# Modulated transformer block: attention, mLSTM and feed-forward by fast block products

A Trainium2 kernel in Tile, and a series of changes to it. Each change is traced through the code, then its result is given.

The kernel normalises and modulates the tokens, runs attention and mLSTM branches with gates, and then a feed-forward layer; three column ranges `TILES` of 352 tokens cover 1024 prompt and 32 sample tokens. In the projections and the feed-forward layer each fp32 operand is split into a high and a low part, and `PASSES` takes three matmuls per product on the tensor engine. Most weights are fetched through the `wraw` pool and split into `wsp` tiles by `Weights`, while `Side` steps generators such as `early_forms` and `late_forms` between matmuls. The feed-forward layer builds sums of activation blocks in `FORMS`: the early ones in `room` slots and `h2`, the late ones in `spots` and in new `x2` tiles that replace the `xq` tiles. Slot releases and tracked dependences on tiles and PSUM banks order the engines.

## The inputs

The reference program's inputs, by name, type and shape:

~~~text
x_prompt: float32 [1, 1024, 1024]
x_sample: float32 [1, 32, 1024]
cache_k: float32 [1, 1, 128, 8, 64]
cache_v: float32 [1, 1, 128, 8, 64]
state_conv: float32 [1, 1, 3, 1024]
state_C: float32 [1, 1, 4, 128, 128]
state_n: float32 [1, 1, 4, 128]
state_m: float32 [1, 1, 4]
c_prompt: float32 [1, 1024]
c_sample: float32 [1, 1024]
w_ada: float32 [1, 1024, 6144]
b_ada: float32 [1, 6144]
g_mix: float32 [1, 1024]
w_in: float32 [1, 1024, 5640]
b_if: float32 [1, 8]
conv_w: float32 [1, 4, 1024]
conv_b: float32 [1, 1024]
rel_bias: float32 [1, 8, 320]
mh_gain: float32 [1, 512]
w_br_att: float32 [1, 512, 1024]
w_br_mlstm: float32 [1, 512, 1024]
w_out: float32 [1, 1024, 1024]
g_ffn: float32 [1, 1024]
w_gate_up: float32 [1, 1024, 5632]
w_down: float32 [1, 2816, 1024]
g_final: float32 [1024]
~~~

## The kernel

This version passes the check below. Parts that the changes do not touch are left out, as marked.

~~~python
from contextlib import ExitStack
import concourse.bass as bass
import concourse.tile as tile
from concourse import mybir
from concourse.masks import make_identity
from concourse._compat import with_exitstack
F32 = mybir.dt.float32
F32R = mybir.dt.float32r
BF16 = mybir.dt.bfloat16
AF = mybir.ActivationFunctionType
ALU = mybir.AluOpType
ENG = mybir.EngineType
PSUM = bass.MemoryType.PSUM
DRAM = bass.MemoryType.DRAM
P = 128
D = 1024
S = 1024
TS = 32
T = S + TS
NT = 352
TILES = [(0, NT), (NT, 2 * NT), (2 * NT, 3 * NT)]
KD = D // P
H = 8
DH = 64
MH = 4
DFF = 2816
NF = DFF // P
EPS = 1e-6
BIG = 1e30
WIN = 640
FLEN = 767
NB = 9
NC = NB * MH
QA, KA, VA, QM, KM, VM, OM, GT, GA, GM = 0, 512, 1024, 1536, 2048, 2560, 3072, 3584, 3592, 4616
R_ADA, R_GMIX, R_GFFN, R_GAIN, R_CW, R_CB, R_C = 0, 48, 56, 64, 68, 100, 108
PASSES = ((0, 0), (1, 0), (0, 1))
ROWS = ((slice(0, DH), slice(DH, P)), (slice(DH, P), slice(0, DH)))
def col_segments(lo, hi):
    out = []
    if lo < S:
        out.append((0, lo, min(hi, S)))
    if hi > S:
        out.append((1, max(lo, S), hi))
    return out
class Weights:
    def __init__(self):
        self.blocks = []
        self.loaded = self.split_n = self.done = 0
        self.ahead = 2
        self.hold = None
    def add(self, block):
        self.blocks.append(block)
    def advance(self):
# ... lines 54 to 57 left out
        while True:
# ... lines 59 to 69 left out
            else:
                return
    def load(self, n):
        while self.loaded < n:
            x = self.blocks[self.loaded]
            x[3] = x[0]()
            self.loaded += 1
    def use(self, w):
        self.advance()
        assert any(w is x for x in self.blocks[self.done:self.split_n])
        return w[3]
    def used(self, w):
        w[2] -= 1
class Side:
    def __init__(self):
        self.jobs = []
        self.later = []
    def start(self, gen, steps, ticks, delay=0):
        job = [gen, steps / ticks, -delay * steps / ticks]
        self.jobs.append(job)
        return job
    def step(self, job):
        try:
            next(job[0])
            return True
        except StopIteration:
            self.jobs.remove(job)
            return False
    def tick(self):
        for job in list(self.jobs):
            job[2] += job[1]
            while job[2] >= 1.0 and job in self.jobs:
                job[2] -= 1.0
                self.step(job)
    def drain(self, job):
        while job in self.jobs:
            self.step(job)
    def flush(self, n=1 << 30):
        while self.later and n:
            self.later.pop(0)()
            n -= 1
# ... lines 111 to 120 left out
):
# ... lines 122 to 127 left out
    cp = ctx.enter_context(tc.tile_pool(name="const", bufs=1))
    slots = ctx.enter_context(tc.tile_pool(name="slots", bufs=16))
    wraw = ctx.enter_context(tc.tile_pool(name="wraw", bufs=3))
    wsp = ctx.enter_context(tc.tile_pool(name="wsp", bufs=4))
    tmp = ctx.enter_context(tc.tile_pool(name="tmp", bufs=4))
    dr = ctx.enter_context(tc.tile_pool(name="scratch", bufs=1, space=DRAM))
    mm_cm = tc.tile_pool(name="mm", bufs=3, space=PSUM)
    mm = mm_cm.__enter__()
    ps_cm = tc.tile_pool(name="ps", bufs=1, space=PSUM)
# ... lines 137 to 140 left out
    def nm(s):
        uid[0] += 1
        return f"{s}_{uid[0]}"
    def slot(shape, dt=F32):
        return slots.tile(shape, dt, tag="s", name=nm("s"))
    def tmpt(shape=(P, T), dt=F32):
        return tmp.tile(list(shape), dt, tag="t", name=nm("t"))
    def mmt():
        return mm.tile([P, 512], F32, tag="mm", name=nm("mm"))
    def ps_s():
        return ps.tile([P, 1024], F32, tag="S", name=nm("psS"))
    def ps_t():
        return ps.tile([P, 1024], F32, tag="PT", name=nm("psT"))
    def ps_v():
        return ps.tile([P, 512], F32, tag="pv", name=nm("psV"))
    def f(ap):
        return ap.bitcast(F32)
    side = Side()
    W = Weights()
    ident = cp.tile([P, P], F32, name="ident")
    make_identity(nc, ident)
    ones = cp.tile([P, 2], F32, name="ones")
    pool.memset(ones, 1.0)
    rows2 = cp.tile([P, 2], F32, name="rows2")
# ... lines 165 to 167 left out
    mhalf = cp.tile([P, 16], F32, name="mhalf")
# ... lines 169 to 171 left out
    def param_loads():
        for row, src in ((R_C, c_prompt), (R_C + 8, c_sample), (R_ADA, b_ada), (R_GMIX, g_mix), (R_GFFN, g_ffn),
                         (R_GAIN, mh_gain), (R_CB, conv_b)):
            act.dma_start(prow[row:row + src.shape[-1] // P], src.rearrange("o (r c) -> (o r) c", c=P))
        act.dma_start(prow[R_CW:R_CW + 32], conv_w.rearrange("o j (r c) -> (o j r) c", c=P))
# ... lines 177 to 185 left out
    NR = R_C + 16
    cols = cp.tile([P, NR], F32, name="cols")
    csil = cp.tile([P, KD, 2], F32, name="csil")
    cmix = cp.tile([P, 2, KD], F32, name="cmix")
    def param_cols():
        pt = ps_v()
        pe.transpose(pt[:, :NR], prow[:NR], ident[:NR, :NR])
        dve.tensor_copy(cols, pt[:, :NR])
        act.activation(csil, cols[:, R_C:R_C + 16].rearrange("p (c k) -> p k c", c=2), AF.Silu)
        for c in range(2):
            pool.tensor_copy(cmix[:DH, c], csil[:DH, :, c])
            pool.tensor_copy(cmix[DH:, c], csil[DH:, :, 1 - c])
    def bc2(ap):
        return ap.unsqueeze(1).to_broadcast([P, 2, KD])
    def bcast_cols(dst, col, widths, base):
        at, i = base, 0
        while i < len(widths):
            pt = mmt()
            o, start = 0, at
            while i < len(widths) and o + widths[i] <= 512:
                n = widths[i]
                pe.matmul(pt[:, o:o + n], col[:n, i:i + 1].to_broadcast([n, P]), ident[:n, :n],
                          start=True, stop=True)
                o += n
                i += 1
            act.activation(dst[:, start:start + o], pt[:, :o], AF.Copy)
            at += o
    ssq = cp.tile([P, NB], F32, name="ssq")
    pool.memset(ssq, 1.0)
    rstd = cp.tile([P, NB], F32, name="rstd")
    xres = dr.tile([KD, P, T], F32, name="xres")
    xTs, xns = [], []
    for j in range(KD):
        if j % 2 == 0:
            xT2 = slot([P, 2, T])
        xTs.append(xT2[:, j % 2])
    was = []
    def load_ada(n):
        while len(was) < n:
            wa = slot([P, 2048])
            sp.dma_start(wa, w_ada[len(was) * P:(len(was) + 1) * P, 0:2048])
            was.append(wa)
    load_ada(KD)
    def square_sum(i):
        n = P if i < 8 else TS
        src = xtok[i] if i < 8 else xsm
        junk = tmpt((P, D), BF16)
        dve.tensor_tensor_reduce(junk[:n], src, src, 1.0, 0.0, ALU.mult, ALU.add, ssq[:n, i:i + 1])
    def x_transposes(g, j):
        pt = mmt()
        for i in range(4):
            pe.transpose(pt[:, i * P:(i + 1) * P], xtok[g * 4 + i][:, j * P:(j + 1) * P], ident)
        act.activation(xTs[j][:, g * 512:(g + 1) * 512], pt, AF.Copy)
    for g in range(2):
        for i in range(4):
# ... lines 241 to 246 left out
    for j0 in range(0, KD, 4):
# ... lines 248 to 250 left out
        for j in range(j0, j0 + 4):
            act.activation(xTs[j][:, S:T], pt[:, (j - j0) * TS:(j - j0 + 1) * TS], AF.Copy)
    pool.tensor_scalar(ssq, ssq, 1.0 / D, EPS, op0=ALU.mult, op1=ALU.add)
    pool.tensor_tensor(rstd, ssq, mhalf[:, :NB], op=ALU.pow)
    RB = tmpt()
    psA = [ps_s(), ps_t()]
    NV = 7
    acv = [tmpt((P, NV * P)) for _ in range(2)]
    def first_ada():
        W.load(3)
        for k in range(KD):
            c = csil[:, k].unsqueeze(1).to_broadcast([P, DH, 2])
            for b in (*range(8, 16), *range(NV, 8)):
                out = psA[b // 8][:, (b % 8) * P:(b % 8 + 1) * P]
                pe.matmul(out.rearrange("p (r c) -> p r c", c=2), was[k][:, b * P:(b + 1) * P], c,
                          start=(k == 0 and b in (NV, 8, 12)), stop=(k == KD - 1), skip_group_check=True)
            for c in range(2):
                if k == 0:
                    dve.tensor_scalar(acv[c], was[k][:, :NV * P], csil[:, k, c:c + 1], None, op0=ALU.mult)
                else:
                    dve.scalar_tensor_tensor(acv[c], was[k][:, :NV * P], csil[:, k, c:c + 1], acv[c],
                                             op0=ALU.mult, op1=ALU.add)
            if k == 0:
                bcast_cols(RB, rstd, [P] * 8 + [TS], 0)
    def row_sums(a, b):
        for b in range(a, b):
            for c in range(2):
                out = psA[0][:, b * P:(b + 1) * P].rearrange("p (r c) -> p r c", c=2)[:, :, c]
                pe.matmul(out, acv[c][:, b * P:(b + 1) * P], ones[:, 0:1].to_broadcast([P, DH]),
                          start=(b + c == 0), stop=True, skip_group_check=True)
    sh1 = cp.tile([P, 2, KD], F32, name="sh1")
    s1 = cp.tile([P, 2, KD], F32, name="s1")
    def first_mod(i, a=0, b=KD):
        x = (sh1, s1)[i][:, :, a:b]
        p3 = psA[i].rearrange("p (b r) -> p r b", r=P)
        o = R_ADA + 8 * i
        dve.tensor_tensor(x, p3[:, 0:2, a:b], cols[:, o + a:o + b].unsqueeze(1).to_broadcast([P, 2, b - a]),
                          op=ALU.add)
        if i:
            dve.scalar_tensor_tensor(s1, s1, 1.0, bc2(cols[:, R_GMIX:R_GMIX + 8]), op0=ALU.add, op1=ALU.mult)
    hs = []
    def scaled_x(j, lo=0, hi=T):
        if j % 2 == 0 and lo == 0:
            xn2 = slot([P, 2, T])
            xns.extend([xn2[:, 0], xn2[:, 1]])
        for c, a, b in col_segments(lo, hi):
            dve.scalar_tensor_tensor(xns[j][:, a:b], xTs[j][:, a:b], s1[:, c, j:j + 1], RB[:, a:b],
                                     op0=ALU.mult, op1=ALU.mult)
    def high_h(j, lo=0, hi=T):
        if lo == 0:
            hs.append(slot([P, 2, T], F32R))
        for c, a, b in col_segments(lo, hi):
            act.activation(hs[j][:, 0, a:b], xns[j][:, a:b], AF.Identity, bias=sh1[:, c, j:j + 1])
    def low_h(j, lo=0, hi=T):
        for c, a, b in col_segments(lo, hi):
            dve.scalar_tensor_tensor(hs[j][:, 1, a:b], xns[j][:, a:b], sh1[:, c, j:j + 1], f(hs[j][:, 0, a:b]),
                                     op0=ALU.add, op1=ALU.subtract)
    def first_h(j):
        if j:
            high_h(j)
            scaled_x(j + 1) if j + 1 < KD else None
            low_h(j)
            return
        for lo, hi in TILES:
            scaled_x(0, lo, hi)
            high_h(0, lo, hi)
        row_sums(2, NV)
        first_split(0)
        first_mod(0, 2)
        for lo, hi in TILES:
            low_h(0, lo, hi)
        scaled_x(1)
    def wsplit_tile():
        return wsp.tile([P, 2, 4, P], F32R, tag="wsp", name=nm("wsp"))
    def split_to(dst, src, eng=dve):
        act.activation(dst[:, 0], src, AF.Copy)
        eng.tensor_tensor(dst[:, 1], src, f(dst[:, 0]), op=ALU.subtract)
    def weight(parts, nk, uses=3, home=None):
        def load():
            raw = wraw.tile([P, KD, P], F32, tag="wraw", name=nm("wraw"))
            k = 0
            for src in parts:
                n = src.shape[0] // P
                sp.dma_start(raw[:, k:k + n], src.rearrange("(k p) c -> p k c", p=P))
                k += n
            return raw
        def split(raw):
            if home is slots:
                t = slot([P, 2, KD, P], F32R)
                wt = [t[:, :, :4], t[:, :, 4:]]
            else:
                wt = [wsplit_tile() for _ in range(0, nk, 4)]
            for i, t in enumerate(wt):
                n = min(4, nk - 4 * i)
                split_to(t[:, :, :n], raw[:, 4 * i:4 * i + n], pool if (W.done or home is slots) and not hm_n[1] else dve)
            return wt
        return [load, split, uses, None, 0 if home is slots else -(-nk // 4)]
    def unit(w, w0, xt, lo, hi, last=True):
        wt = W.use(w)
        pt = mmt()
        n = len(xt)
        for k in range(n):
            for q, (a, b) in enumerate(PASSES):
                pe.matmul(pt[:, :hi - lo], wt[(w0 + k) // 4][:, a, (w0 + k) % 4], xt[k][:, b, lo:hi],
                          start=(k == 0 and q == 0), stop=(k == n - 1 and q == 2))
            if k % 2 == 0 and k:
                side.flush(1)
            if k % 2 == 1:
                side.tick()
        if last:
            W.used(w)
        return pt[:, :hi - lo]
    first = {}
    first_ws = []
    def first_split(half):
        for w in W.blocks[:2]:
            if half == 0:
                first_ws.append(w[3])
                w[3] = [wsplit_tile(), wsplit_tile()]
        for w, raw in zip(W.blocks, first_ws):
            split_to(w[3][half], raw[:, 4 * half:4 * half + 4])
        W.split_n = 2
    def first_units(ws):
        for k in range(KD):
            first_h(k)
            if k == 0:
                S, PT = ps_s(), ps_t()
                pts = [[mmt() for _ in TILES], [S[:, :512], S[:, 512:], PT[:, :512]]]
                wts = [w[3] for w in ws]
            if k == 1:
                first_split(1)
                W.ahead = 3
            if k == 6:
                W.advance()
            order = [(i, q, t) for i in range(2) for q in PASSES for t in range(3)]
            if k == 0:
                order.sort(key=lambda x: x[1][1])
            if k == KD - 1:
                order.sort(key=lambda x: (x[0], x[2]))
            for i, (a, b), t in order:
                lo, hi = TILES[t]
                pe.matmul(pts[i][t][:, :hi - lo], wts[i][k // 4][:, a, k % 4], hs[k][:, b, lo:hi],
                          start=(k == 0 and a + b == 0), stop=(k == KD - 1 and b == 1))
        for w, pt in zip(ws, pts):
            first[id(w)] = [p[:, :hi - lo] for p, (lo, hi) in zip(pt, TILES)]
            for _ in TILES:
                W.used(w)
    def units(w):
        done = first.get(id(w))
        for t, (lo, hi) in enumerate(TILES):
            yield lo, hi, done[t] if done else unit(w, 0, hs, lo, hi)
    gp_cm = tc.tile_pool(name="gates", bufs=1)
    gp = gp_cm.__enter__()
    att_cm = tc.tile_pool(name="att", bufs=2)
    ap_ = att_cm.__enter__()
    ya_d = dr.tile([4, P, T], F32, name="ya_d")
    rb_d = dr.tile([H, P, FLEN], F32, name="rb_d")
    g_d = dr.tile([16, P, T], F32, name="g_d")
    m_d = dr.tile([NC, P], F32, name="m_d")
    def w_cols(c0, home=None):
        return weight([w_in[:, c0:c0 + P]], KD, 3, home)
    plan = []
    att_q, att_k, att_v, vst_t, kf_t, vf_t = {}, {}, {}, {}, {}, {}
    def k_block(hp):
        w = w_cols(KA + hp * P)
        def run():
            kt = att_k[hp] = slot([P, 2, T], F32R)
            kf = ap_.tile([P, T - 512], F32, tag="kf", name=nm("kf"), bufs=1)
            for lo, hi, pt in units(w):
                for hh, (u, v) in enumerate(ROWS):
                    act.activation(kt[u, hh, lo:hi], pt[u], AF.Copy)
                a = max(lo, 512)
                if a < hi:
                    act.activation(kf[:, a - 512:hi - 512], pt[:, a - lo:], AF.Copy)
                for hh, (u, v) in enumerate(ROWS):
                    dve.tensor_tensor(kt[v, hh, lo:hi], pt[u], f(kt[u, hh, lo:hi]), op=ALU.subtract)
            W.advance()
            side.later += [lambda: None, lambda: k_tail(hp, kf), lambda: sample_tail(kf[:, 512:], new_k_s, hp)]
        run.w = w
        return run
    def k_tail(hp, kf):
        pt = mmt()
        for i in range(4):
            pe.transpose(pt[:, i * P:(i + 1) * P], kf[:, i * P:(i + 1) * P], ident)
        put_tokens(pt, new_k_p, hp)
    def sample_tail(src, out, hp):
        pt = mmt()
        pe.transpose(pt[:TS, :P], src, ident)
        stg = ap_.tile([P, 4, P], F32, tag="stg", name=nm("stg"), bufs=2)
# ... lines 440 to 442 left out
    def put_tokens(pt, out, hp):
        stg = ap_.tile([P, 4, P], F32, tag="stg", name=nm("stg"), bufs=2)
        act.activation(stg, pt.rearrange("p (i c) -> p i c", i=4), AF.Copy)
        act.dma_start(out[0, 0].rearrange("(i p) h d -> p i (h d)", p=P)[:, :, hp * P:(hp + 1) * P], stg)
# ... lines 447 to 478 left out
    def v_sample(hp, vf):
        vst = vst_t[hp] = ap_.tile([TS, 2, 2, DH], F32R, tag="vst", name=nm("vst"))
        stg = sample_tail(vf[:, S:T], new_v_s, hp)
        split_heads(vst, stg.rearrange("p (h d) -> p h d", h=2), dve)
    def low_queries(hp, lo, hi):
        for hh, (u, v) in enumerate(ROWS):
            dve.tensor_tensor(q_low[0][u, hh, lo:hi], q_raw[hp][u, lo:hi], f(att_q[hp][u, hh, lo:hi]), op=ALU.subtract)
# ... lines 486 to 509 left out
        def run():
            raw = tmpt()
            for lo, hi in TILES:
                pt = unit(w, 0, hs, lo, hi)
                act.activation(raw[:, lo:hi], pt, AF.Copy)
            sp.dma_start(g_d[2 * j + g], raw)
# ... lines 516 to 520 left out
    def cache_loads():
        ckv = tmpt((P, 2, 512))
        sp.dma_start(ckv[:, 0], cache_k[0, 0].rearrange("t h d -> t (h d)"))
        sp.dma_start(ckv[:, 1], cache_v[0, 0].rearrange("t h d -> t (h d)"))
        sp.dma_start(rb_d, bass.AP(rel_row.tensor, rel_row.offset, [[FLEN, H], [0, P], [1, FLEN]]))
        return ckv
# ... lines 527 to 540 left out
    def rel_bias_tile(h):
        bt = ap_.tile([P, WIN], F32, tag="bias", name=nm("bias"))
# ... lines 543 to 547 left out
    def attention(hp):
# ... lines 549 to 557 left out
        def scores(it):
# ... lines 559 to 563 left out
            st = ap_.tile([P, WIN], F32, tag="st", name=nm("st"), bufs=3)
            mx = ap_.tile([P, 4], F32, tag="mx", name=nm("mx"), bufs=4)
# ... lines 566 to 588 left out
        def normalise(st, mx, n, w):
            dve.reciprocal(mx[:n, 3:4], mx[:n, 2:3])
            pool.tensor_scalar(st[:n, :w], st[:n, :w], mx[:n, 3:4], 1.0, op0=ALU.mult, op1=ALU.mult)
        def transposed(st, n, w):
            pT = ps_t()
            pv = ap_.tile([P, 2, WIN], F32R, tag="pT", name=nm("pT"))
# ... lines 595 to 605 left out
        def low_part(pT, pv, cuts):
            for m, a, b in cuts:
                dve.tensor_tensor(pv[:m, 1, a:b], pT[:m, a:b], f(pv[:m, 0, a:b]), op=ALU.subtract)
# ... lines 609 to 652 left out
    ATT_STEPS = 22
    GT9 = gp.tile([P, NB, 8], F32, name="gates9")
    bif = gp.tile([P, 8], F32, name="bif")
    scol = gp.tile([P, 24], F32, name="scol")
    vms = gp.tile([TS, 2, 2, P + 1], F32, name="vms")
    gw = gp.tile([P, 6, NC], F32, name="gw")
    gt = gp.tile([NC, 7, P], F32, name="gt")
    mrow = gp.tile([1, 4, NC], F32, name="mrow")
    mcol = gp.tile([NC, 2], F32, name="mcol")
    wc = gp.tile([P, 4, NC], F32, name="wc")
    ncv = gp.tile([P, 6, KD], F32, name="ncv")
    tri = gp.tile([P, P], F32, name="tri")
    maskbig = gp.tile([P, P], F32, name="maskbig")
# ... lines 666 to 668 left out
    def conv_state():
        sp.dma_start(tri[:24], state_conv[0, 0].rearrange("j (r c) -> (j r) c", c=P))
# ... lines 671 to 683 left out
    def vm_block(pr):
        wd = 256 + (8 if pr == 0 else 0)
        def load():
            raw = slot([P, KD, 264])
            sp.dma_start(raw[:, :, :256],
                         w_in[:, VM + pr * 256:VM + (pr + 1) * 256].rearrange("(k p) c -> p k c", p=P))
            if pr == 0:
                sp.dma_start(raw[:, :, 256:264], w_in[:, GT:GT + 8].rearrange("(k p) c -> p k c", p=P))
            return raw
        def split(raw):
            wh, wl = slot([P, KD, 264], F32R), slot([P, KD, 264], F32R)
            def piece(k):
                h, r = wh[:, k:k + 2, :wd], raw[:, k:k + 2, :wd]
                act.activation(h, r, AF.Copy)
                pool.tensor_tensor(wl[:, k:k + 2, :wd], r, f(h), op=ALU.subtract)
# ... lines 699 to 728 left out
    def gcol(i):
        return gw[:, i].rearrange("p (b h) -> p b h", b=NB)
# ... lines 731 to 864 left out
    def mlstm(pr):
# ... lines 866 to 869 left out
        C = mp.tile([P, 2, P + 1], F32, tag="C", name=nm("C"), bufs=3)
        pool.memset(C, 0.0)
        st = {"C": C}
        Cs = mp.tile([P, 2, P + 1], F32, tag="Cs", name=nm("Cs"))
# ... lines 874 to 880 left out
        def state_out(C, oc, on):
            for hh in range(2):
                sp.dma_start(oc[0, 0, h0 + hh], C[:, hh, :P])
                sp.dma_start(on[0, 0, h0 + hh:h0 + hh + 1].rearrange("o d -> d o"), C[:, hh, P:P + 1])
        def first(i):
            n = P if i < 8 else TS
            t0 = i * P
            mb = mp.tile([P, 2, P], F32, tag="mb", name=nm("mb"), bufs=3)
# ... lines 889 to 896 left out
            Wt = mp.tile([P, 2, P], F32, tag="W", name=nm("W"), bufs=3)
# ... lines 898 to 902 left out
            kw = mp.tile([P, 2, P], F32, tag="kw", name=nm("kw"))
# ... lines 904 to 908 left out
        def weigh(pa, Wt, n):
            sv = pa[:n, :256].rearrange("p (h t) -> p h t", h=2)[:, :, :n]
            dve.scalar_tensor_tensor(Wt[:n, :, :n], sv, P ** -0.5, Wt[:n, :, :n], op0=ALU.mult, op1=ALU.mult)
        def second(i, Wt, kw, n, t0):
# ... lines 913 to 915 left out
            C = st["C"]
# ... lines 917 to 926 left out
            num = mp.tile([P, 2, P + 1], F32, tag="num", name=nm("num"), bufs=4)
# ... lines 928 to 931 left out
            Cn = mp.tile([P, 2, P + 1], F32, tag="C", name=nm("C"), bufs=3)
# ... lines 933 to 938 left out
            dn = mp.tile([P, 4, 2], F32, tag="dn", name=nm("dn"), bufs=3)
# ... lines 940 to 943 left out
            sq = mp.tile([P, P], F32, tag="sq", name=nm("sq"))
# ... lines 945 to 950 left out
        def scaled(num, dn, n):
            for hh in range(2):
                dve.tensor_scalar(num[:n, hh, :P], num[:n, hh, :P], dn[:n, 1, hh:hh + 1], dn[:n, 3, hh:hh + 1],
                                  op0=ALU.mult, op1=ALU.mult)
# ... lines 955 to 979 left out
    ML_STEPS = 2 * (NB + 3) + 2
    amod2 = cp.tile([P, 4, 2, KD], F32, name="amod2")
    gt1, sh2, s2, gt2 = (amod2[:, i] for i in range(4))
    def ada_tile():
        return gp.tile([P, 512], F32, tag="wa", name=nm("wa"), bufs=2)
    ada_tiles = {}
    def ada_load(n):
        if n < 8 * KD:
            ch, k = divmod(n, KD)
            wa = ada_tiles[n] = ada_tile()
            sp.dma_start(wa, w_ada[k * P:(k + 1) * P, 2 * D + ch * 512:2 * D + (ch + 1) * 512])
# ... lines 991 to 1021 left out
    ADA_STEPS = 160
# ... lines 1023 to 1026 left out
        def run():
            if b % 2 == 0:
                om[b // 2] = slot([P, 2, T])
            for lo, hi in TILES:
                pt = unit(w, 0, hs, lo, hi)
                act.activation(om[b // 2][:, b % 2, lo:hi], pt, AF.Copy)
# ... lines 1033 to 1054 left out
    BR_STEPS = 12
    def chain(*gens):
        for g in gens:
            yield from g
    def b_qkv(hp):
        return [k_block(hp), v_block(hp), q_block(hp)]
    gates = [(g, j) for j in range(KD) for g in range(2)]
    def b_gates(a, b):
        return [gate_block(g, j) for g, j in gates[a:b]]
    def mix(a, b):
        out = []
        for i, x in enumerate(a):
            out.append(x)
            out += b[i * len(b) // len(a):(i + 1) * len(b) // len(a)]
        return out
    def open_mls():
        att_cm.__exit__(None, None, None)
        mls_cm = tc.tile_pool(name="mls", bufs=2)
        mp_t.append(mls_cm.__enter__())
        mp_t.append(mls_cm)
# ... lines 1075 to 1098 left out
    class Seven:
        def __init__(self, src):
            self.s = {}
            raw = {}
            def load(c):
                raw[c] = wraw.tile([P, KD, P], F32, tag="wraw", name=nm("wraw"))
                sp.dma_start(raw[c], src(c).rearrange("(k p) c -> p k c", p=P))
            def a(i, j):
                return raw[i][:, 4 * j:4 * j + 4]
# ... lines 1108 to 1120 left out
                def split(_):
                    sums(*names)
                    t = wsplit_tile()
                    split_to(t, src())
                    return [t]
# ... lines 1126 to 1136 left out
    class Fifteen:
        FORMS = (8, 12, 14, 11, 9, 3, 6, 2, 5, 13, 1, 10, 0, 4, 7)
# ... lines 1139 to 1161 left out
        def load(self, i):
            if i == 3:
                self.raw[i] = hk_pool[0].tile([P, 4, P], F32, tag="spare", name=nm("spare"))
                return
            if i == 2 and hk_pool:
                raw = hk_pool[0].tile([P, KD, P], F32, tag="raw", name=nm("raw"))
            else:
                raw = wraw.tile([P, KD, P], F32, tag="wraw", name=nm("wraw"))
            self.raw[i] = raw
            sp.dma_start(raw, self.rows[i].rearrange("(k p) c -> p k c", p=P))
        def block(self, dst, x=None, op=None, y=None, loads=()):
            def a(ij):
                return self.raw[ij[0]][:, 4 * ij[1]:4 * ij[1] + 4]
            def ld():
                for i in loads:
                    if i < 3:
                        self.load(i)
            def make():
                if 3 in loads:
                    self.load(3)
                if op is not None:
                    self.eng.tensor_tensor(a(dst), a(x), a(y), op=op)
# ... lines 1184 to 1192 left out
    def last_blocks(src):
        raw = []
        def load():
            raw.append(wraw.tile([P, KD, P], F32, tag="wraw", name=nm("wraw")))
            sp.dma_start(raw[0], src.rearrange("(k p) c -> p k c", p=P))
        def split(i):
# ... lines 1199 to 1203 left out
            return [t]
        return [[load if i == 0 else lambda: None, lambda _, i=i: split(i), 2, None, 1] for i in range(3)]
    def gate_up(c, fb):
        return w_gu[:, c * DFF + fb * P:c * DFF + (fb + 1) * P]
# ... lines 1208 to 1210 left out
    NPLAIN = 3
# ... lines 1212 to 1216 left out
    def down(k0, k1, j):
        return w_down[k0 * P:k1 * P, j * P:(j + 1) * P]
    NSEVEN = 2
    KP = NF - NSEVEN * KD
# ... lines 1221 to 1240 left out
    for w in [w for ws in w_d1 for w in ws]:
        W.add(w)
    first_ada()
    row_sums(0, 2)
    first_mod(1)
    first_mod(0, 0, 2)
    for j in range(KD):
        sp.dma_start(xres[j], xTs[j])
    first_units([run.w for run in segs[0][1][:2]])
    W.ahead = 2
    for i, (before, blocks, gen, steps) in enumerate(segs):
        before()
        job = None
        if i == 1:
            ada = side.start(ada_rest(), ADA_STEPS, 495)
        if gen is not None:
            ticks = sum(4 * run.w[2] for run in blocks)
            delay = 13 if i >= 5 else 0
            job = side.start(gen(), steps, ticks - delay - 4, delay)
        for run in blocks:
            run()
        if job:
            side.drain(job)
    side.drain(ada)
    side.flush()
    mp_t[1].__exit__(None, None, None)
    gp_cm.__exit__(None, None, None)
    x2p = ctx.enter_context(tc.tile_pool(name="x2p", bufs=1))
    def x2_tile(dt=F32):
        return x2p.tile([P, 2, T], dt, tag="x2", name=nm("x2"), bufs=4)
    xq = [x2_tile() for _ in range(4)]
    x2 = [xq[j % 4][:, j // 4] for j in range(KD)]
    sl_pool = []
    def open_sl():
        cm = tc.tile_pool(name="sl", bufs=7)
        sl_pool[:] = [cm.__enter__(), cm]
    def close_sl():
        sl_pool[1].__exit__(None, None, None)
# ... lines 1279 to 1299 left out
    def third_tile():
        return sl_pool[0].tile([P, NT], F32, tag="sl", name=nm("sl"))
    def statistics(lo, hi):
        subs = [(a, min(a + P, hi)) for a in range(lo, hi, P)]
        pt = ps_v()
        rs = sl_pool[0].tile([P, 2, 4], F32, tag="rs", name=nm("rs"), bufs=2)
# ... lines 1306 to 1316 left out
    def second_norm(tiles):
        todo, known = [], {}
        for i, (lo, hi) in enumerate(tiles):
# ... lines 1320 to 1327 left out
            for j in range(KD):
                if len(h2) <= j:
                    h2.append(slot([P, 2, T], F32R))
                for c, a, b in col_segments(lo, hi):
                    hv = x2[j][:, a:b]
                    dve.scalar_tensor_tensor(hv, hv, s2[:, c, j:j + 1], rb2[:, a:b], op0=ALU.mult, op1=ALU.mult)
                    act.activation(h2[j][:, 0, a:b], hv, AF.Identity, bias=sh2[:, c, j:j + 1])
                if todo:
                    low(*todo.pop())
                todo.append((j, lo, hi))
                if j == 1 and i + 1 < len(tiles):
                    after = tiles[i + 1]
                    while after[0] not in sq_last:
                        yield
                    known[after[0]] = statistics(*after)
                yield
        low(*todo.pop())
    def low(j, lo, hi):
        for c, a, b in col_segments(lo, hi):
            hv = x2[j][:, a:b]
            dve.scalar_tensor_tensor(h2[j][:, 1, a:b], hv, sh2[:, c, j:j + 1], f(h2[j][:, 0, a:b]),
                                     op0=ALU.add, op1=ALU.subtract)
            act.activation(hv, hv, AF.Identity, bias=sh2[:, c, j:j + 1])
        normed[lo] = normed.get(lo, 0) + 1
    a_d = dr.tile([NF, P, T], F32, name="a_d")
    thirds = [slice(lo, hi) for lo, hi in TILES]
    FORMS = [[None] * 4 for _ in range(15)]
    room = []
    def piece(tl, n):
        return tl[:, :, thirds[n]]
    def pipelined(items):
        last = []
        for sums, dst, src in items:
            for eng, o, x, op, y in sums:
                eng.tensor_tensor(o, x, y, op=op)
            last.append((dst, src))
            yield from parts_of(last)
        for _ in range(2):
            last.append((None, None))
            yield from parts_of(last)
    def parts_of(last):
        if last[-2:-1] and last[-2][0] is not None:
            dst, src = last[-2]
            act.activation(dst[:, 0], src, AF.Copy)
        if last[-3:-2] and last[-3][0] is not None:
            dst, src = last[-3]
            dve.tensor_tensor(dst[:, 1], src, f(dst[:, 0]), op=ALU.subtract)
            lows[0] += 1
        yield
    lows = [0]
    pace = [0.0]
    LATE_ORDER = ((5, 0), (1, 0), (0, 0), (4, 0), (7, 0), (5, 1), (5, 2), (5, 3),
                  (1, 1), (0, 1), (4, 1), None, None, (1, 2), (0, 2), (7, 1), None,
                  (1, 3), (4, 2), (7, 2), None, None, (0, 3), (4, 3), (7, 3))
    late = {}
    def early_forms():
        plus, minus = ALU.add, ALU.subtract
        def add(o, x, op, y):
            return (dve, o, x, op, y)
        def form(r, p, i, *sums):
            while i >= len(room) or room[i] is None:
                t, n = slot([P, 2, T], F32R), i - i % 3
                room.extend([None] * (n + 3 - len(room)))
                room[n:n + 3] = [piece(t, n) for n in range(3)]
            FORMS[r][p] = room[i]
            return list(sums), room[i], sums[-1][1]
        def items():
            spare = tmpt()
            for turn, p in enumerate((0, 3, 1, 2)):
                u, v = 2 * turn, 9 + 4 * turn
                for r, (tl, n) in {8: (h2[p], 0), 9: (h2[p], 2), 12: (h2[p + 4], 0), 10: (h2[p + 4], 1)}.items():
                    FORMS[r][p] = piece(tl, n)
                b0, b1 = [[xq[p][:, i, t] for t in thirds] for i in range(2)]
                x = third_tile()
                yield form(14, p, u, add(x, b0[2], plus, b1[2]))
                y = third_tile()
                yield form(2, p, v, add(y, x, minus, b1[0]))
                x = third_tile()
                yield form(3, p, v + 1, add(x, y, minus, b0[0]))
                x = third_tile()
                yield form(11, p, u + 1, add(x, b0[1], plus, b1[1]))
                y = third_tile()
                yield form(6, p, v + 2, add(y, x, minus, b0[0]), add(y, y, minus, b1[0]))
                x = third_tile()
                yield form(13, p, v + 3 if turn < 3 else 8, add(x, b1[1], minus, b0[2]))
                o = {1: b1[0], 7: b1[2], 0: b0[0], 4: b0[2], 5: b1[1]}
                if p == 3:
                    o[0], o[4], o[7] = (spare[:, t] for t in thirds)
                elif p == 2:
                    o[4], o[7] = xq[3][:, 0, thirds[0]], xq[3][:, 0, thirds[2]]
                elif p == 1:
                    o[7] = xq[3][:, 0, thirds[1]]
                late[p] = o
                yield [add(o[1], b1[2], minus, b1[0]), add(o[7], b1[1], plus, b1[2])], None, None
                yield [add(o[0], b0[1], minus, b0[0]), add(o[4], b0[1], plus, b0[2]),
                       add(o[5], o[0], plus, b1[1])], None, None
        yield from pipelined(items())
    def late_forms():
        def items():
            free = list(spots)
            for x in LATE_ORDER:
                if x is None:
                    yield [], None, None
                    continue
                r, p = x
                if not free:
                    t = x2_tile(F32R)
                    free += [piece(t, n) for n in range(3)]
                FORMS[r][p] = free.pop(0)
                yield [], FORMS[r][p], late[p][r]
        lows[0] = 0
        yield from pipelined(items())
    def gate_unit(fb, t):
        lo, hi = t
        pg = unit(w_f[fb][0], 0, h2, lo, hi)
        sl = third_tile()
        act.activation(sl, pg, AF.Silu)
        return sl
    def up_unit(fb, t, sl, at):
        lo, hi = t
        pu = unit(w_f[fb][1], 0, h2, lo, hi)
        dve.tensor_tensor(at[:, lo:hi], pu, sl, op=ALU.mult)
    normed = {}
    for pi, tiles in enumerate(parts):
        if pi == 1:
            job = side.start(second_norm(parts[0]), 15, 50)
        for j in range(KD):
            for lo, hi in tiles:
# ... lines 1456 to 1461 left out
                else:
                    sq = third_tile()
                    act.activation(sq, x2[j][:, lo:hi], AF.Square)
                    if j < KD - 1:
                        pool.tensor_tensor(ss[:, lo:hi], ss[:, lo:hi], sq, op=ALU.add)
                    else:
                        sq_last[lo] = sq
                        if (lo, hi) == TILES[1]:
                            side.drain(job)
                            job = side.start(chain(second_norm(parts[1]), early_forms()), 9, 10)
            a, b = tiles[0][0], tiles[-1][1]
            sp.dma_start(xres[j][:, a:b], x2[j][:, a:b])
    spots = [piece(t, n) for ts, n in ((h2[:4], 1), (h2[4:], 2)) for t in ts]
    W.ahead = 4
    acts = [tmpt(), tmpt()]
    for t in TILES:
        while normed.get(t[0], 0) < KD:
            side.step(job)
        for fb in range(2):
            up_unit(fb, t, gate_unit(fb, t), acts[fb])
# ... lines 1482 to 1494 left out
    pb_cm = tc.tile_pool(name="psb", bufs=1, space=PSUM)
    pb = pb_cm.__enter__()
    hk_cm = tc.tile_pool(name="hk", bufs=1)
    hk_pool.append(hk_cm.__enter__())
    turn = [0]
    def bank(n=NT):
        i = turn[0] % 8
        t = pb.tile([P, 512], F32, tag=f"b{i}", name=nm("psb")) if i < 5 else mmt()
        turn[0] += 1
        return t[:, :n]
    def times(w, x, acc, start=True, stop=True, onto=False):
        wt, = W.use(w)
        for k in range(4):
# ... lines 1508 to 1512 left out
    PARTS = {
# ... lines 1514 to 1518 left out
    ONTO = {3: 14, 6: 11, 1: 2, 0: 5, 4: 13, 7: 10}
    def fifteen_products(x, rows, done, beside):
# ... lines 1521 to 1523 left out
        for w, r in zip(x.blocks, x.FORMS):
            beside(r)
            if r in ONTO:
                y = times(w, FORMS[r], banks.pop(ONTO[r]), onto=True)
            else:
                y = times(w, FORMS[r], bank())
                banks[r] = y
            complete = []
            for i, n, sign in PARTS[r]:
                c = rows[i][:, thirds[n]]
                if (i, n) not in first:
                    first.add((i, n))
# ... lines 1536 to 1539 left out
                else:
                    dve.tensor_tensor(c, c, y, op=ALU.add if sign > 0 else ALU.subtract)
                left.remove((i, n))
                if (i, n) not in left:
# ... lines 1544 to 1546 left out
    def hk_row():
        return hk_pool[0].tile([P, T], F32, tag="row", name=nm("row"))
    put_off = []
    def run_put_off():
        while put_off:
            put_off.pop(0)()
    class Act:
        def __init__(self, fb, y):
            self.fb, self.y, self.rows, self.done = fb, y, {}, []
        def complete(self, c, x, n):
            t = thirds[n]
            if c == 0:
                act.activation(x[:, t], x[:, t], AF.Silu)
# ... lines 1560 to 1563 left out
            if len(self.done) == 6:
                sp.dma_start(a_d[self.fb], self.y)
    def late_steps(r):
        pace[0] += 1.5
        need = max([i + 1 for i, x in enumerate(x for x in LATE_ORDER if x) if x[0] == r], default=0)
        while job in side.jobs and (pace[0] >= 1 or lows[0] < need):
            pace[0] -= 1
            side.step(job)
    for i in range(0, len(fifteen), 2):
        fb = NPLAIN + 3 * i // 2
        g0, u0, g1 = tmpt(), hk_row(), tmpt()
        a0 = Act(fb, g0)
        def run(x, rows):
            fifteen_products(x, [y for _, _, y in rows], lambda i, n: rows[i][0].complete(*rows[i][1:], n), late_steps)
# ... lines 1578 to 1584 left out
    open_sl()
    xq = [x2_tile() for _ in range(4)]
    x2 = [xq[j % 4][:, j // 4] for j in range(KD)]
    cut = TILES[2][0]
    BEFORE = 12
    FIRST = BEFORE + 3 * KD
    free = [(0, x) for x in room[8:15] + spots]
    free += [(BEFORE, x) for r in (8, 9, 12, 10, 14, 11) for x in FORMS[r]]
    through = [0]
    steps = []
    NAMES = ("B11", "B21", "T1", "T2", "B22", "T3", "T4")
    operands = [{n: [None] * 4 for n in NAMES} for _ in range(NSEVEN)]
    piece_of = {}
    def split_step(after, src, place, key):
        need, x = free.pop(0)
        def run():
            place[key] = x
            split_to(x, src)
        steps.append((max(need, after), 1, run))
        return x
    def plan_group(g, fetch_at, sums_at, work_at, behind=()):
        def block(p, i):
            return x2[p][:, thirds[i]]
        def fetch(p):
            src = a_d[KP + g * KD + p][:, :cut]
            steps.append((fetch_at, 0, lambda: sp.dma_start(x2[p][:, :cut], src)))
        def subtract(dst, x, y, at=work_at):
            steps.append((at, 1, lambda: dve.tensor_tensor(block(*dst), block(*x), block(*y), op=ALU.subtract)))
        for p in range(KD):
# ... lines 1614 to 1625 left out
    def fetch_step(after, dst, src):
        steps.append((after, 0, lambda: sp.dma_start(dst, src)))
# ... lines 1628 to 1640 left out
        def fetch(k):
            def run():
                raws[k] = third_tile()
                sp.dma_start(raws[k], a_d[k][:, cut:])
            steps.append((at, 0, run))
        def split(k):
            need, x = free.pop(0)
            def run():
                piece_of[k, 2] = x
                split_to(x, raws[k])
# ... lines 1651 to 1659 left out
    def run_steps(units):
        while steps and steps[0][0] <= through[0] and steps[0][1] <= units:
            units -= steps[0][1]
            steps.pop(0)[2]()
    def beside(units=2):
        through[0] += 1
        run_steps(units)
# ... lines 1667 to 1717 left out
        def product(name, acc=None):
            acc = times(next(b), o[name], bank() if acc is None else acc, onto=acc is not None)
            beside(1 + through[0] % 2)
            return acc
        def add(*dsts):
            for dst, acc in dsts:
                dve.tensor_tensor(dst, dst, acc, op=ALU.add)
# ... lines 1725 to 1741 left out
    class Finish:
        def __init__(self, a, b):
            self.a, self.b, self.py = a, b, (bank(512), bank(512))
            self.st = sl_pool[0].tile([P, 4], F32, tag="fst", name=nm("fst"), bufs=4)
            self.y = tmpt((P, D))
            self.parts = 0
# ... lines 1748 to 1774 left out
    class End:
        def __init__(self):
            self.cuts = [(a, min(a + P, T)) for a in range(cut, T, P)]
            self.py = [(bank(512), bank(512)) for _ in self.cuts]
            self.st = sl_pool[0].tile([P, 4, 3], F32, tag="est", name=nm("est"), bufs=1)
# ... lines 1780 to 1856 left out
_INS = ["x_prompt", "x_sample", "cache_k", "cache_v", "state_conv", "state_C", "state_n", "state_m",
        "c_prompt", "c_sample", "w_ada", "b_ada", "g_mix", "w_in", "b_if", "conv_w", "conv_b", "rel_bias",
        "mh_gain", "w_br_att", "w_br_mlstm", "w_out", "g_ffn", "w_gate_up", "w_down", "g_final"]
_KV = (1, 1, 512, H, DH)
_OUTS = [(1, S, D), (1, TS, D), _KV, _KV, (1, 1, 3, D), (1, 1, MH, P, P), (1, 1, MH, P), (1, 1, MH),
         (1, 1, TS, H, DH), (1, 1, TS, H, DH), (1, 1, 3, D), (1, 1, MH, P, P), (1, 1, MH, P), (1, 1, MH)]
def kernel(**inputs):
# ... lines 1864 to 1870 left out
    for name in _INS:
# ... lines 1872 to 1876 left out
        args.append(nc.dram_tensor(f"in_{name}_dram", a.shape, _mybir.dt.from_np(a.dtype), kind="ExternalInput").ap())
    for i, shape in enumerate(_OUTS):
        args.append(nc.dram_tensor(f"out_{i}_dram", shape, F32, kind="ExternalOutput").ap())
# ... lines 1880 to 1884 left out
~~~

## The check

Each version is built for the chip and then run in the instruction-level simulator with its race detector on. The run must end, and the outputs must be finite and agree with the reference within bounds. A version can fail by a data race (a PSUM bank conflict among them), a semaphore race, a deadlock, NaN or inf, wrong values, a read of memory that it has not written, or a refusal by the build. The simulator fills memory that was never written with NaN and refuses most reads of bytes that still belong to an earlier tile. Tile gives a tile its slot at its first write; tiles of one tag take their slots in the order in which the code first writes them, while other ready work may be reordered; a deadlock over slots is found when the kernel is built.

## Change 1, to the kernel above

~~~diff
--- before.py
+++ after.py
@@ -225,7 +225,7 @@
             wa = slot([P, 2048])
             sp.dma_start(wa, w_ada[len(was) * P:(len(was) + 1) * P, 0:2048])
             was.append(wa)
-    load_ada(KD)
+    load_ada(5)
     def square_sum(i):
         n = P if i < 8 else TS
         src = xtok[i] if i < 8 else xsm
@@ -257,6 +257,7 @@
     NV = 7
     acv = [tmpt((P, NV * P)) for _ in range(2)]
     def first_ada():
+        load_ada(KD)
         W.load(3)
         for k in range(KD):
             c = csil[:, k].unsqueeze(1).to_broadcast([P, DH, 2])
@@ -275,8 +276,7 @@
     def row_sums(a, b):
         for b in range(a, b):
             for c in range(2):
-                out = psA[0][:, b * P:(b + 1) * P].rearrange("p (r c) -> p r c", c=2)[:, :, c]
-                pe.matmul(out, acv[c][:, b * P:(b + 1) * P], ones[:, 0:1].to_broadcast([P, DH]),
+                pe.matmul(psA[0][:, b * P + c:b * P + c + 1], acv[c][:, b * P:(b + 1) * P], ones[:, 0:1],
                           start=(b + c == 0), stop=True, skip_group_check=True)
     sh1 = cp.tile([P, 2, KD], F32, name="sh1")
     s1 = cp.tile([P, 2, KD], F32, name="s1")
@@ -1372,13 +1372,8 @@
         if last[-3:-2] and last[-3][0] is not None:
             dst, src = last[-3]
             dve.tensor_tensor(dst[:, 1], src, f(dst[:, 0]), op=ALU.subtract)
-            lows[0] += 1
-        yield
-    lows = [0]
-    pace = [0.0]
-    LATE_ORDER = ((5, 0), (1, 0), (0, 0), (4, 0), (7, 0), (5, 1), (5, 2), (5, 3),
-                  (1, 1), (0, 1), (4, 1), None, None, (1, 2), (0, 2), (7, 1), None,
-                  (1, 3), (4, 2), (7, 2), None, None, (0, 3), (4, 3), (7, 3))
+        yield
+    LATE = (5, 0, 1, 4, 7)
     late = {}
     def early_forms():
         plus, minus = ALU.add, ALU.subtract
@@ -1393,7 +1388,7 @@
             return list(sums), room[i], sums[-1][1]
         def items():
             spare = tmpt()
-            for turn, p in enumerate((0, 3, 1, 2)):
+            for turn, p in enumerate((0, 1, 3, 2)):
                 u, v = 2 * turn, 9 + 4 * turn
                 for r, (tl, n) in {8: (h2[p], 0), 9: (h2[p], 2), 12: (h2[p + 4], 0), 10: (h2[p + 4], 1)}.items():
                     FORMS[r][p] = piece(tl, n)
@@ -1412,31 +1407,27 @@
                 yield form(13, p, v + 3 if turn < 3 else 8, add(x, b1[1], minus, b0[2]))
                 o = {1: b1[0], 7: b1[2], 0: b0[0], 4: b0[2], 5: b1[1]}
                 if p == 3:
-                    o[0], o[4], o[7] = (spare[:, t] for t in thirds)
+                    o[1], o[4], o[7] = (spare[:, t] for t in thirds)
                 elif p == 2:
-                    o[4], o[7] = xq[3][:, 0, thirds[0]], xq[3][:, 0, thirds[2]]
-                elif p == 1:
                     o[7] = xq[3][:, 0, thirds[1]]
-                late[p] = o
+                late[p] = [o[r] for r in LATE]
                 yield [add(o[1], b1[2], minus, b1[0]), add(o[7], b1[1], plus, b1[2])], None, None
                 yield [add(o[0], b0[1], minus, b0[0]), add(o[4], b0[1], plus, b0[2]),
                        add(o[5], o[0], plus, b1[1])], None, None
         yield from pipelined(items())
     def late_forms():
-        def items():
-            free = list(spots)
-            for x in LATE_ORDER:
-                if x is None:
-                    yield [], None, None
-                    continue
-                r, p = x
+        free = list(spots)
+        items = []
+        for p in range(4):
+            for r, src in zip(LATE, late[p]):
                 if not free:
+                    yield from pipelined(items)
+                    items = []
                     t = x2_tile(F32R)
                     free += [piece(t, n) for n in range(3)]
                 FORMS[r][p] = free.pop(0)
-                yield [], FORMS[r][p], late[p][r]
-        lows[0] = 0
-        yield from pipelined(items())
+                items.append(([], FORMS[r][p], src))
+        yield from pipelined(items)
     def gate_unit(fb, t):
         lo, hi = t
         pg = unit(w_f[fb][0], 0, h2, lo, hi)
@@ -1564,11 +1555,11 @@
             if len(self.done) == 6:
                 sp.dma_start(a_d[self.fb], self.y)
     def late_steps(r):
-        pace[0] += 1.5
-        need = max([i + 1 for i, x in enumerate(x for x in LATE_ORDER if x) if x[0] == r], default=0)
-        while job in side.jobs and (pace[0] >= 1 or lows[0] < need):
-            pace[0] -= 1
-            side.step(job)
+        if r == LATE[0]:
+            side.drain(job)
+        for _ in range(2):
+            if job in side.jobs:
+                side.step(job)
     for i in range(0, len(fifteen), 2):
         fb = NPLAIN + 3 * i // 2
         g0, u0, g1 = tmpt(), hk_row(), tmpt()
~~~

The change splits the `load_ada` calls, narrows `row_sums` to single columns, reorders `early_forms`, and makes `late_forms` go by `p`, drained at `LATE[0]`. Two things are to be checked: whether every `late[p]` source in an `xq` tile has been read before `late_forms` needs its slot for a new `x2_tile`, and whether `row_sums` leaves complete sums in the `psA[0]` columns that `first_mod` reads.

Tag `x2` has `bufs=4`, which the four `xq` tiles fill. The 8 `spots` take the five entries of `p == 0` and forms 5, 0, 1 of `p == 1`. Each time `free` is empty, `yield from pipelined(items)` issues every pending copy and subtract before `x2_tile(F32R)`. The new tiles so follow (1, 1), (5, 2), (4, 2) and (0, 3), by which the sources in `xq[0]`, `xq[1]`, `xq[2]` and `xq[3]` have been read in turn. `late[2]`'s form 7 lies in `xq[3][:, 0, thirds[1]]`, written after the turn of `p == 3` has read that block, and is split in the batch ending at (0, 3). The drain at form 5 precedes every product of a late form.

`psA[0]` spans two banks. `b + c == 0` clears the bits of blocks 0 to 3; block 7's `k == 0` matmul cleared those of 4 to 7. The Trainium skill's PSUM page says a matmul overwrites where the bit is clear, so columns `b * P + c` of blocks 0 to 6 each receive one complete 128-partition sum. `first_mod` reads only `p3[:, 0:2, a:b]`, which is these columns and block 7's first two, filled by `first_ada`.

Verdict: it passes the check.

Result: the version passed the check.

## Change 2, to the kernel above

~~~diff
--- before.py
+++ after.py
@@ -1378,7 +1378,7 @@
     pace = [0.0]
     LATE_ORDER = ((5, 0), (1, 0), (0, 0), (4, 0), (7, 0), (5, 1), (5, 2), (5, 3),
                   (1, 1), (0, 1), (4, 1), None, None, (1, 2), (0, 2), (7, 1), None,
-                  (1, 3), (4, 2), (7, 2), None, None, (0, 3), (4, 3), (7, 3))
+                  (1, 3), (4, 2), (7, 2), (0, 3), (4, 3), (7, 3))
     late = {}
     def early_forms():
         plus, minus = ALU.add, ALU.subtract
~~~

The change removes the last two `None` entries from `LATE_ORDER`, so `(0, 3)` follows `(7, 2)` directly in `late_forms`. Two things are to be checked: whether the `x2` slot for the tile that begins at `(0, 3)` can be released without depending on that tile's own first write, and whether `late_steps` still has each form's splits issued before `fifteen_products` uses it.

`spots` holds 8 pieces, so the new `x2` tiles begin at (1, 1), (1, 2), (1, 3) and (0, 3). The first three can take the slots of `xq[0]`, `xq[1]` and `xq[2]`, whose sources are read by then. The fourth needs `xq[3]`, which still holds the source of (7, 2) in `xq[3][:, 0, thirds[2]]`. In `parts_of` the step that takes (4, 3) issues the copy into (0, 3), the new tile's first write, and only then the `dve.tensor_tensor` of (7, 2). That subtract reads the old source and the high half of (7, 2), which lies in the third new tile. It needs nothing from the fourth, so it can be scheduled ahead and frees the slot; no circle forms.

`late_steps` counts `need` over `x for x in LATE_ORDER if x`, and `lows[0]` grows only for a real `dst`. Both skip `None`, so forms 5, 1, 0, 4, 7 still need 8, 15, 18, 19, 20 subtracts. `beside(r)` runs before `times(w, FORMS[r]` and loops while `lows[0] < need`, so every split is issued before its product.

Verdict: it passes the check.

Result: the version passed the check.

## Change 3, on top of change 1

~~~diff
--- before.py
+++ after.py
@@ -220,12 +220,13 @@
             xT2 = slot([P, 2, T])
         xTs.append(xT2[:, j % 2])
     was = []
+    first_ws, first_cols = [], (KA, VA)
     def load_ada(n):
         while len(was) < n:
             wa = slot([P, 2048])
             sp.dma_start(wa, w_ada[len(was) * P:(len(was) + 1) * P, 0:2048])
             was.append(wa)
-    load_ada(5)
+    load_ada(KD)
     def square_sum(i):
         n = P if i < 8 else TS
         src = xtok[i] if i < 8 else xsm
@@ -253,16 +254,17 @@
     pool.tensor_scalar(ssq, ssq, 1.0 / D, EPS, op0=ALU.mult, op1=ALU.add)
     pool.tensor_tensor(rstd, ssq, mhalf[:, :NB], op=ALU.pow)
     RB = tmpt()
-    psA = [ps_s(), ps_t()]
+    psA = [ps_v(), ps_t()]
+    RW = (DH, P)
     NV = 7
     acv = [tmpt((P, NV * P)) for _ in range(2)]
     def first_ada():
-        load_ada(KD)
-        W.load(3)
+        first_load()
         for k in range(KD):
-            c = csil[:, k].unsqueeze(1).to_broadcast([P, DH, 2])
             for b in (*range(8, 16), *range(NV, 8)):
-                out = psA[b // 8][:, (b % 8) * P:(b % 8 + 1) * P]
+                n = RW[b // 8]
+                out = psA[b // 8][:, (b % 8) * n:(b % 8 + 1) * n]
+                c = csil[:, k].unsqueeze(1).to_broadcast([P, n // 2, 2])
                 pe.matmul(out.rearrange("p (r c) -> p r c", c=2), was[k][:, b * P:(b + 1) * P], c,
                           start=(k == 0 and b in (NV, 8, 12)), stop=(k == KD - 1), skip_group_check=True)
             for c in range(2):
@@ -273,16 +275,26 @@
                                              op0=ALU.mult, op1=ALU.add)
             if k == 0:
                 bcast_cols(RB, rstd, [P] * 8 + [TS], 0)
+    def first_load():
+        for _ in range(2):
+            first_ws.append(wraw.tile([P, KD, P], F32, tag="wraw", name=nm("wraw")))
+        for half in range(2):
+            for raw, c in zip(first_ws, first_cols):
+                sp.dma_start(raw[:, 4 * half:4 * half + 4], w_in[512 * half:512 * half + 512, c:c + P].rearrange(
+                    "(k p) c -> p k c", p=P))
+        W.loaded = 2
+        W.load(3)
     def row_sums(a, b):
         for b in range(a, b):
             for c in range(2):
-                pe.matmul(psA[0][:, b * P + c:b * P + c + 1], acv[c][:, b * P:(b + 1) * P], ones[:, 0:1],
-                          start=(b + c == 0), stop=True, skip_group_check=True)
+                out = psA[0][:, b * DH:(b + 1) * DH].rearrange("p (r c) -> p r c", c=2)[:, :, c]
+                pe.matmul(out, acv[c][:, b * P:(b + 1) * P], ones[:, 0:1].to_broadcast([P, DH // 2]),
+                          start=False, stop=True, skip_group_check=True)
     sh1 = cp.tile([P, 2, KD], F32, name="sh1")
     s1 = cp.tile([P, 2, KD], F32, name="s1")
     def first_mod(i, a=0, b=KD):
         x = (sh1, s1)[i][:, :, a:b]
-        p3 = psA[i].rearrange("p (b r) -> p r b", r=P)
+        p3 = psA[i].rearrange("p (b r) -> p r b", r=RW[i])
         o = R_ADA + 8 * i
         dve.tensor_tensor(x, p3[:, 0:2, a:b], cols[:, o + a:o + b].unsqueeze(1).to_broadcast([P, 2, b - a]),
                           op=ALU.add)
@@ -294,17 +306,24 @@
             xn2 = slot([P, 2, T])
             xns.extend([xn2[:, 0], xn2[:, 1]])
         for c, a, b in col_segments(lo, hi):
-            dve.scalar_tensor_tensor(xns[j][:, a:b], xTs[j][:, a:b], s1[:, c, j:j + 1], RB[:, a:b],
-                                     op0=ALU.mult, op1=ALU.mult)
+            x = xns[j][:, a:b]
+            if c == 0:
+                dve.scalar_tensor_tensor(x, xTs[j][:, a:b], s1[:, c, j:j + 1], RB[:, a:b], op0=ALU.mult, op1=ALU.mult)
+            else:
+                pool.tensor_tensor(x, xTs[j][:, a:b], RB[:, a:b], op=ALU.mult)
+                pool.tensor_scalar(x, x, s1[:, c, j:j + 1], sh1[:, c, j:j + 1], op0=ALU.mult, op1=ALU.add)
     def high_h(j, lo=0, hi=T):
         if lo == 0:
             hs.append(slot([P, 2, T], F32R))
         for c, a, b in col_segments(lo, hi):
-            act.activation(hs[j][:, 0, a:b], xns[j][:, a:b], AF.Identity, bias=sh1[:, c, j:j + 1])
+            act.activation(hs[j][:, 0, a:b], xns[j][:, a:b], AF.Identity, bias=sh1[:, c, j:j + 1] if c == 0 else 0.0)
     def low_h(j, lo=0, hi=T):
         for c, a, b in col_segments(lo, hi):
-            dve.scalar_tensor_tensor(hs[j][:, 1, a:b], xns[j][:, a:b], sh1[:, c, j:j + 1], f(hs[j][:, 0, a:b]),
-                                     op0=ALU.add, op1=ALU.subtract)
+            x, o, h = xns[j][:, a:b], hs[j][:, 1, a:b], f(hs[j][:, 0, a:b])
+            if c == 0:
+                dve.scalar_tensor_tensor(o, x, sh1[:, c, j:j + 1], h, op0=ALU.add, op1=ALU.subtract)
+            else:
+                pool.tensor_tensor(o, x, h, op=ALU.subtract)
     def first_h(j):
         if j:
             high_h(j)
@@ -314,9 +333,7 @@
         for lo, hi in TILES:
             scaled_x(0, lo, hi)
             high_h(0, lo, hi)
-        row_sums(2, NV)
-        first_split(0)
-        first_mod(0, 2)
+        row_sums(2, 5)
         for lo, hi in TILES:
             low_h(0, lo, hi)
         scaled_x(1)
@@ -361,11 +378,9 @@
             W.used(w)
         return pt[:, :hi - lo]
     first = {}
-    first_ws = []
     def first_split(half):
         for w in W.blocks[:2]:
             if half == 0:
-                first_ws.append(w[3])
                 w[3] = [wsplit_tile(), wsplit_tile()]
         for w, raw in zip(W.blocks, first_ws):
             split_to(w[3][half], raw[:, 4 * half:4 * half + 4])
@@ -378,6 +393,8 @@
                 pts = [[mmt() for _ in TILES], [S[:, :512], S[:, 512:], PT[:, :512]]]
                 wts = [w[3] for w in ws]
             if k == 1:
+                first_mod(0, 2)
+            if k == 2:
                 first_split(1)
                 W.ahead = 3
             if k == 6:
@@ -385,12 +402,19 @@
             order = [(i, q, t) for i in range(2) for q in PASSES for t in range(3)]
             if k == 0:
                 order.sort(key=lambda x: x[1][1])
+                order.insert(12, None)
             if k == KD - 1:
                 order.sort(key=lambda x: (x[0], x[2]))
-            for i, (a, b), t in order:
+            for x in order:
+                if x is None:
+                    row_sums(5, NV)
+                    continue
+                i, (a, b), t = x
                 lo, hi = TILES[t]
                 pe.matmul(pts[i][t][:, :hi - lo], wts[i][k // 4][:, a, k % 4], hs[k][:, b, lo:hi],
                           start=(k == 0 and a + b == 0), stop=(k == KD - 1 and b == 1))
+            if k == 0:
+                first_mod(0, 2)
         for w, pt in zip(ws, pts):
             first[id(w)] = [p[:, :hi - lo] for p, (lo, hi) in zip(pt, TILES)]
             for _ in TILES:
@@ -1241,6 +1265,7 @@
     for w in [w for ws in w_d1 for w in ws]:
         W.add(w)
     first_ada()
+    first_split(0)
     row_sums(0, 2)
     first_mod(1)
     first_mod(0, 0, 2)
~~~

The change moves `psA[0]` to `ps_v()`, loads the first two weights in halves, reschedules `row_sums`, `first_split` and `first_mod`, and moves sample-column work to `pool`. Two things are to be checked: whether `row_sums` with `start=False` overwrites clear columns in the bank holding block `NV`, and whether each column of `sh1` is written before `scaled_x` reads it for the sample columns.

The `pv` tile is one bank of 512 columns, and `RW[0]` gives eight blocks of 64. Block `NV` at `k == 0` is the only matmul there with `start` true. The Trainium skill's PSUM page states that it clears the bits of the whole bank in the quadrants written, here all four, and then sets those of its own columns, 448 to 511. `row_sums(0, 2)`, `row_sums(2, 5)` and `row_sums(5, NV)` follow `first_ada()` and write each column `64b + 2r + c` of blocks 0 to 6 once. The bits there are clear, so `start=False` overwrites, and `first_mod` reads columns `64b` and `64b + 1`.

For `c == 1`, `scaled_x(j)` reads `sh1[:, 1, j]`. Columns 0 and 1 come from `first_mod(0, 0, 2)`, ahead of `first_units`, and serve `scaled_x(0)` and `scaled_x(1)`. At the end of `k == 0`, after both remaining `row_sums` calls, `first_mod(0, 2)` writes columns 2 to 7. `scaled_x(2)` runs in `first_h(1)`, after that. The call at `k == 1` rewrites equal values from unchanged sums.

Verdict: it passes the check.

Result: the version passed the check.

## Change 4, on top of change 2

~~~diff
--- before.py
+++ after.py
@@ -1393,7 +1393,7 @@
             return list(sums), room[i], sums[-1][1]
         def items():
             spare = tmpt()
-            for turn, p in enumerate((0, 3, 1, 2)):
+            for turn, p in enumerate((0, 1, 3, 2)):
                 u, v = 2 * turn, 9 + 4 * turn
                 for r, (tl, n) in {8: (h2[p], 0), 9: (h2[p], 2), 12: (h2[p + 4], 0), 10: (h2[p + 4], 1)}.items():
                     FORMS[r][p] = piece(tl, n)
~~~

The change reorders the turns of `early_forms` from `(0, 3, 1, 2)` to `(0, 1, 3, 2)`, leaving the buffers assigned in `o` as they were. Two things are to be checked: whether `late_forms` gets each `x2_tile` slot only after the old tile's `late` sources are read, and whether `xq[3][:, 0, thirds[1]]` is written as `o[7]` only after the sums for `p == 3` have read it.

`LATE_ORDER` and the places in `o` are those of the version it starts from. After 8 `spots`, new `x2` tiles begin at (1, 1), (1, 2), (1, 3) and (0, 3). The last sources in `xq[0]`, `xq[1]` and `xq[2]` belong to (7, 0), (4, 1) and (0, 2), all split earlier. `xq[3]` waits for the subtract of (7, 2), which reads no part of the fourth new tile. The slots hold.

`xq[3][:, 0, thirds[1]]` is `b0[1]` in the turn of `p == 3`. That turn reads it in `form(11, ...)`, in `add(o[0], b0[1], minus, b0[0])` and in `add(o[4], b0[1], plus, b0[2])`, and `o[5]` is built from `o[0]`. In the order `(0, 1, 3, 2)` the turn of `p == 1` comes first, and its `add(o[7], b1[1], plus, b1[2])` writes that same third. The block of `p == 3` is lost before any of these sums has used it.

The tracked dependences keep this order faithfully, and every byte has been written, so nothing is refused. Forms 11, 6 (built from form 11's sum), 0, 4 and 5 of `p == 3` carry a foreign sum for tokens 352 to 703, and the prompt output is wrong.

Verdict: it gives wrong values.

Result: the version gave wrong values.

~~~text
output 0 (1, 1024, 1024): relative error 4.697e-01 (under 2e-2 is asked for); farthest at (0, 653, 946): -28.203622817993164 for 47.503963470458984
output 1 (1, 32, 1024): relative error 3.071e-06 (under 2e-2 is asked for); farthest at (0, 9, 737): 1.0118122100830078 for 1.0120412111282349
output 2 (1, 1, 512, 8, 64): relative error 4.797e-07 (under 2e-2 is asked for); farthest at (0, 0, 125, 0, 48): -3.9675042629241943 for -3.967508554458618
output 3 (1, 1, 512, 8, 64): relative error 4.768e-07 (under 2e-2 is asked for); farthest at (0, 0, 357, 3, 11): -4.43547248840332 for -4.435476303100586
output 4 (1, 1, 3, 1024): relative error 4.385e-07 (under 2e-2 is asked for); farthest at (0, 0, 2, 125): 2.3683559894561768 for 2.368353843688965
[cut]
~~~
